# A change to a kernel

A Trainium2 kernel in raw Bass. Each change is traced through the code before it is run; then its result is given, and at the end why.

## The inputs

From the reference program:

~~~python
D_MODEL = 1024
BATCH = 1
SEQ = 256
DEPTH = 2
N_MIXERS = 2
N_GLA_LAYERS = (DEPTH + 1) // 2
N_SB_LAYERS = DEPTH // 2
D_FF = 2816
EPS = 1e-6
GLA_HEADS = 4
GLA_DK = D_MODEL // 2
GLA_DV = D_MODEL
GLA_HK = GLA_DK // GLA_HEADS
GLA_HV = GLA_DV // GLA_HEADS
GLA_GATE_RANK = 16
GLA_GATE_TAU = 16.0
GLA_CHUNK = 64
GLA_IN_COLS = GLA_DK + GLA_DK + GLA_DV + GLA_DV + GLA_GATE_RANK
SB_HEADS = 16
SB_HD = D_MODEL // SB_HEADS
SB_QBLOCK = 128
SB_IN_COLS = 3 * D_MODEL
DEPTH_2 = 1
N_META = 16
NORM_EPS = 1e-6
SSM_WIDTH = D_MODEL // 2
SSM_GROUP = 16
SSM_GROUPS = SSM_WIDTH // SSM_GROUP
SSM_STATE = 64
ML_WIDTH = D_MODEL
ML_HEADS = 4
ML_HEAD_DIM = ML_WIDTH // ML_HEADS
ML_CHUNK = 64
ML_CONV = 4
ML_QKV_BLOCK = 4
PEER_HEADS = 8
PEER_NKEYS = 128
PEER_EXPERTS = PEER_NKEYS * PEER_NKEYS
PEER_TOPK = 16
PEER_QDIM = 256
PEER_HALF = PEER_QDIM // 2
PEER_TOKEN_BLOCK = 256
IN_COLS = SSM_WIDTH + 2 * ML_WIDTH + 2 * D_MODEL
_drawn_inputs = setup_inputs
def setup_inputs(seed=0):
    out = dict(first_inputs(seed))
    for name, value in second_inputs(seed + 1).items():
        if name != "x":
            out[name + "_2"] = value
    return out
def setup_inputs(seed=0):
    import zlib
    import numpy as np
    out = dict(_drawn_inputs(seed))
    spreads = {}
    factors = {'ffn2_norm': 3.636,
     'gla_o_norm': 3.187,
     'ssm_a_re_2': 64.0,
     'ssm_a_im_2': 40.656,
     'ssm_log_dt_2': 42.64,
     'ssm_b_re_2': 51.456,
     'ssm_b_im_2': 51.44,
     'ssm_c_re_2': 53.32,
     'ssm_c_im_2': 53.64,
     'ssm_w_glu_2': 10.582,
     'ssm_b_glu_2': 178.587,
     'ml_conv_b_2': 3.092,
     'ml_norm_g_2': 4.697,
     'norm2_g_2': 5.113,
     'final_norm_g_2': 21.953,
     'ml_skip_2': 3.249}
    for name, (base, spread) in spreads.items():
        noise = np.random.default_rng([zlib.crc32(name.encode()), seed]).standard_normal(out[name].shape)
        drawn = base * np.exp(spread * noise) if base else spread * noise
        out[name] = __import__('jax').numpy.asarray(drawn.astype(out[name].dtype))
    for name, factor in factors.items():
        out[name] = (out[name] * factor).astype(out[name].dtype)
    return out
~~~

## The kernel

This version passes the check below. Parts that the changes do not touch are left out, as marked.

~~~python
from contextlib import ExitStack
import numpy as np
import concourse.bass as bass
from concourse import mybir
F32 = mybir.dt.float32
BF16 = mybir.dt.bfloat16
F32R = mybir.dt.float32r
U32 = mybir.dt.uint32
ACT = mybir.ActivationFunctionType
ALU = mybir.AluOpType
AX_X = mybir.AxisListType.X
P = 128
D = 1024
DC = D // P
SEQ = 256
META = 16
TOK = SEQ + META
# ... lines 18 to 21 left out
SB_H, SB_D = 16, 64
# ... lines 23 to 26 left out
S5_LAST = 128
S5_ANGLES = 10
ML_H, ML_D = 4, 256
# ... lines 30 to 35 stand in the diff
WARM = 20
ROUND = 12582912.0
RAW = 6
SPLIT = 4
BODY = 12
def packet_plan():
    at, n = {}, 0
# ... lines 43 to 48 left out
        at[name] = n
        n += count
    return at, n
AT, PACKETS = packet_plan()
SMALL = {}
# ... lines 54 to 61 left out
    SMALL[_name] = (_n, _width)
# ... lines 63 to 66 left out
class Counted:
    def __init__(self, sem):
        self.sem, self.n = sem, 0
    def __call__(self, ins):
        self.n += 1
        return ins.then_inc(self.sem, 1)
    def settle(self, eng):
        eng.wait_ge(self.sem, self.n)
class Arena:
    def __init__(self, tensor, width):
        self.t, self.at, self.width = tensor, 0, width
    def take(self, *dims):
        n = int(np.prod(dims))
        a = self.t[:, self.at:self.at + n]
        self.at += n
        assert self.at <= self.width, self.at
        if len(dims) == 2:
            a = a.rearrange("p (a b) -> p a b", b=dims[1])
        elif len(dims) == 3:
            a = a.rearrange("p (a b c) -> p a b c", b=dims[1], c=dims[2])
# ... lines 87 to 92 stand in the diff
    return ap.unsqueeze(1).to_broadcast([ap.shape[0], n, ap.shape[1]])
def raw_slot(k, n):
    return k.raw[:, n % RAW, :]
def parts_of(k, n):
    return k.split[:, n % SPLIT, 0, :], k.split[:, n % SPLIT, 1, :]
def wait_packet(k, pe, n):
    pe.wait_ge(k.lo_done, n + 1)
# ... lines 100 to 103 left out
def mm_packet(k, pe, n, out, t0=0, T=SEQ, kc=DC, col=0, chunks=None):
    hi, lo = (p.rearrange("p (c m) -> p c m", c=kc) for p in parts_of(k, n))
# ... lines 106 to 108 left out
        last = matmul3(pe, out, hi[:, c, col:col + 128], lo[:, c, col:col + 128],
                       k.xs[:, 0, c, t0:t0 + T], k.xs[:, 1, c, t0:t0 + T], c == 0, c == kc - 1)
    return last
def refill(k, act, n, i=None):
# ... lines 113 to 121 left out
    act.activation(parts_of(k, m)[0], raw_slot(k, m), ACT.Copy).then_inc(k.hi_done, 1)
def split(k, dve, c, src, t0=0, T=SEQ):
    k.dve(dve.tensor_copy(k.xs[:, 0, c, t0:t0 + T], src))
    k.dve.settle(dve)
    return dve.tensor_tensor(k.xs[:, 1, c, t0:t0 + T], src, k.xs[:, 0, c, t0:t0 + T].bitcast(F32), ALU.subtract)
def keep_warm(k, pe, count):
    for _ in range(count):
# ... lines 129 to 132 left out
    for other, sem in k.stage_sem.items():
# ... lines 134 to 153 left out
        last = pe.matmul(k.ps[:, 7, 0:T], k.ones, k.sq[:, c, 0:T], start=(c == 0), stop=(c == DC - 1))
# ... lines 155 to 168 left out
        last = pe.matmul(k.ps[:, 6, t:t + 1], k.rstd[0:1, t * P:(t + 1) * P], k.ones[0:1, 0:1], start=True, stop=True)
# ... lines 170 to 194 left out
        k.dve_tiles += engs.count("D")
# ... lines 196 to 199 left out
    def wait_emptied(self, pe, n):
        if self.engs[n] == "D":
            pe.wait_ge(self.k.dve_emptied, self.base[0] + self.engs[:n + 1].count("D"))
        else:
            pe.wait_ge(self.k.act_emptied, self.base[1] + self.engs[:n + 1].count("A"))
def setup(k, block):
    @block.scalar
    def _(act):
        act.wait_ge(k.x_in, 32)
    @block.vector
    def _(dve):
# ... lines 211 to 218 left out
    def _(pool):
# ... lines 220 to 225 left out
        k.pool(pool.iota(k.iota16, pattern=[[0, 16], [1, 16]], base=0, channel_multiplier=0,
                         allow_small_or_imprecise_dtypes=True))
# ... lines 228 to 244 left out
    def _(pool):
# ... lines 246 to 255 left out
def weights_in(k, block, wstream):
    @block.sync
    def _(sp):
# ... lines 259 to 273 left out
def low_parts(k, block, first, last):
    @block.gpsimd
    def _(pool):
        def one(n, i=None):
            pool.wait_ge(k.hi_done, n + 1 if i is None else i * BODY + (n + 1))
            hi, lo = parts_of(k, n)
            pool.tensor_tensor(lo, raw_slot(k, n), hi.bitcast(F32), ALU.subtract).then_inc(k.lo_done, 1)
        turns = (last - first) // BODY
        if turns > 1:
            with pool.Fori(0, turns) as i:
                for j in range(BODY):
                    one(first + j, i)
        for n in range(first + BODY * turns if turns > 1 else first, last):
            one(n)
def s5_functions(k, act, part):
    sm = k.small
# ... lines 290 to 296 left out
        act.activation(k.s5_half, k.s5_theta, ACT.Sin, scale=0.5).then_inc(k.s5_act, 1)
def s5_steps(k, dve):
    sm = k.small
# ... lines 300 to 305 left out
    def first():
# ... lines 307 to 432 left out
        def one(b, f, n_gate, n_up, first=False):
# ... lines 434 to 461 left out
        def half(w, b, n, wait, first=False):
            pe.wait_ge(k.lo_done, wait)
            hi, lo = (p.rearrange("p (c m) -> p c m", c=DC) for p in parts_of(k, n))
            for c in range(DC):
                if first:
                    pe.wait_ge(k.xl_ready, DC * e + c + 1)
                last = matmul3(pe, (gate_ps, up_ps)[w][b], hi[:, c, :], lo[:, c, :],
                               k.xs[:, 0, c, 0:SEQ], k.xs[:, 1, c, 0:SEQ], c == 0, c == DC - 1)
            last.then_inc(k.tile_done, 1)
# ... lines 471 to 500 left out
    tiles = Tiles(k, ["D"] * 8)
# ... lines 502 to 525 left out
        hi, lo = (p.rearrange("p (c m) -> p c m", c=2) for p in parts_of(k, n0 + j))
# ... lines 527 to 532 left out
def gated_linear_attention(k, block, gain):
    x = k.x[:, :, META:TOK]
    sm, ps = k.small, k.ps
    r, e0, cq = k.norms, k.early, k.turns
# ... lines 537 to 540 left out
    take = k.arena.take
    H, B, C = GLA_H, GLA_B, GLA_C
# ... lines 543 to 557 left out
    rms = take(H, SEQ)
    wlr = sm["w_lr"].rearrange("p (c m) -> p c m", c=DC)
    tiles = Tiles(k, ["D"] * 20)
    p0 = AT["gla_in"]
# ... lines 562 to 570 left out
        k.act(act.activation(az, az, ACT.Exp, scale=-1.0))
# ... lines 572 to 639 left out
        for half in range(2):
# ... lines 641 to 708 left out
        def tile(n):
            f = n if n < 8 else n - 4
            tiles.wait_free(pe, f)
            wait_packet(k, pe, p0 + n)
            mm_packet(k, pe, p0 + n, ps[:, f % 4, 0:SEQ], chunks=None if n else DC * e0).then_inc(k.tile_done, 1)
# ... lines 714 to 728 left out
        for half in range(2):
# ... lines 730 to 733 left out
        def scores(h):
            b = ps[:, 4 + h % 2, :]
            pe.wait_ge(k.gla_qk, 5 * (h + 1))
            if h >= 2:
                pe.wait_ge(k.gla_st, h - 1)
            q = lambda i: eq[:, h, C * i:C * (i + 1)]
            kk = lambda i, lo, n: ek[:, h, off[i] + lo:off[i] + lo + n]
            pe.matmul(b[0:C, 0:C], kk(0, 0, C), q(0), start=True, stop=True)
            pe.matmul(b[:, C:2 * C], kk(1, 0, P), q(1), start=True, stop=True)
            pe.matmul(b[:, 2 * C:3 * C], kk(2, 0, P), q(2), start=True, stop=True)
            pe.matmul(b[:, 3 * C:4 * C], kk(3, 0, P), q(3), start=True, stop=True)
            pe.matmul(b[0:C, 4 * C:5 * C], kk(2, P, C), q(2), start=True, stop=True)
            pe.matmul(b[:, 5 * C:6 * C], kk(3, P, P), q(3), start=True, stop=True).then_inc(k.gla_s, 1)
# ... lines 747 to 777 left out
    k.arena.at = mark
def stick_breaking(k, block, gain):
    x = k.x[:, :, META:TOK]
    ps = k.ps
    r, e0, cq = k.norms, k.early, k.turns
# ... lines 783 to 786 left out
    take = k.arena.take
    qs, ks = take(DC, SEQ), take(DC, SEQ)
    vt = take(2, D)
    ab, spl, w = take(2, 3 * P), take(2, 3 * P), take(2, 3 * P)
    tiles = Tiles(k, ["D"] * 20)
    p0 = AT["sb_in"]
    N3 = 3 * P
    diag = lambda a: a.rearrange("p (j t) -> p j t", j=3)[:, 0:3:2, :]
# ... lines 795 to 824 left out
        steps = list(s5_steps(k, dve))
        def beside(most):
            elements = 0
            while steps and elements < most:
                cost, step = steps.pop(0)
                step()
                k.dve.settle(dve)
                elements += cost + S5_STEP
# ... lines 833 to 846 left out
        for half in range(2):
# ... lines 848 to 888 left out
        for half in range(2):
# ... lines 890 to 925 left out
    k.arena.at = mark
# ... lines 927 to 950 left out
    for n, (sq, T, b) in enumerate(((k.sq, SEQ, 6), (k.sq_gf, TOK, 7))):
# ... lines 952 to 976 left out
    ps, sm = k.ps, k.small
# ... lines 978 to 981 left out
    take = k.arena.take
    k.sq_gf = take(DC, TOK)
    k.arena.at = mark
# ... lines 985 to 991 left out
    p0, pg, po = AT["w_in"], AT["s5_glu"], AT["s5_out"]
    tiles = Tiles(k, ["D"] * 36)
# ... lines 994 to 1103 left out
        def tile(n):
            if n == 3:
                pe.wait_ge(k.var_made, 1)
                pe.wait_ge(k.rms_ready, r + 1)
            tiles.wait_free(pe, n)
            wait_packet(k, pe, p0 + n)
            t0, T = (0, TOK) if n < 12 else (META, SEQ)
            mm_packet(k, pe, p0 + n, ps[:, bank[n % 4], 0:T], t0, T, chunks=None if n else DC * e0
                      ).then_inc(k.tile_done, 1)
# ... lines 1113 to 1159 left out
    k.arena.at = mark
# ... lines 1161 to 1171 left out
def block_diagonals(k, block):
    @block.gpsimd
    def _(pool):
        pool.wait_ge(k.s5_cu, S5_C)
        for m, name in enumerate(("wq", "wk", "wv")):
            for c in range(DC):
                w4 = k.small[name][:, 4 * c:4 * c + 4]
                last = pool.tensor_tensor(k.bd[:, m, c, :].rearrange("p (n j) -> p n j", j=4), bcast(w4, 32),
# ... lines 1180 to 1186 left out
def mlstm(k, block):
    ps, sm = k.ps, k.small
    mark = k.arena.at
    take = k.arena.take
    vt = take(3, D)
    k.arena.at = k.xc_end
# ... lines 1193 to 1205 left out
    old = k.small_all[:, SMALL["c_re"][0]:SMALL["b_im"][0] + SMALL["b_im"][1]]
    hsq = old[:, 0:4 * SEQ].rearrange("p (b t) -> p b t", b=2)
    em = old[:, 4 * SEQ:6 * SEQ].rearrange("p (b t) -> p b t", b=2)
    rms = old[:, 6 * SEQ:8 * SEQ].rearrange("p (b t) -> p b t", b=2)
# ... lines 1210 to 1214 left out
    def _(act):
# ... lines 1216 to 1248 left out
    def _(dve):
# ... lines 1250 to 1275 left out
        for s, (lo, n) in enumerate(spans):
            last = dve.tensor_copy(ccol[0:n, s, :], ps[0:n, 4, 16 * s:16 * s + ML_H])
        last.then_inc(k.ml_dve, 1)
        def weighted(h):
# ... lines 1280 to 1292 left out
            sc = ML_D ** -0.5
# ... lines 1294 to 1339 left out
    def _(pe):
# ... lines 1341 to 1361 left out
        for s, (lo, n) in enumerate(spans):
# ... lines 1363 to 1370 left out
        for s, (lo, n) in enumerate(spans):
# ... lines 1372 to 1381 left out
        def scores(h):
            q = lambda e, lo, hi: qkv[:, 0, 2 * h + e, lo:hi]
            kk = lambda e, s: qkv[:, 1, 2 * h + e, spans[s][0]:spans[s][0] + spans[s][1]]
            if h >= 1:
                pe.wait_ge(k.ml_sT, h)
            for e in range(2):
                pe.matmul(ps[:, 2, 0:SEQ], kk(e, 1), q(e, META, TOK), start=(e == 0), stop=(e == 1))
            for e in range(2):
                pe.matmul(ps[0:META, 2, SEQ:2 * SEQ], kk(e, 0), q(e, META, TOK), start=(e == 0), stop=(e == 1))
            for e in range(2):
                last = pe.matmul(ps[:, 3, 0:P], kk(e, 2), q(e, META + P, TOK), start=(e == 0), stop=(e == 1))
            last.then_inc(k.ml_s, 1)
# ... lines 1394 to 1419 left out
        for h in range(ML_H):
# ... lines 1421 to 1423 left out
            if h + 2 < ML_H:
                stab(h + 2)
            squares(h)
    k.act_tiles += 2 * DC
# ... lines 1428 to 1434 stand in the diff
    @block.tensor
    def _(pe):
        for n in range(8):
            tiles.wait_free(pe, n)
            wait_packet(k, pe, packet + n)
# ... lines 1440 to 1445 stand in the diff
    def _(dve):
        for n in range(8):
            dve.wait_ge(k.tile_done, packet + n + 1)
            g, s = k.sig[:, 16 + n, :], k.sig[:, 8 + n, :]
            dve.tensor_tensor(g, g, ps[:, n % 4, 0:SEQ], ALU.mult).then_inc(k.dve_emptied, 1)
        dve.wait_ge(k.dve_emptied, tiles.base[0] + 8)
        k.dve(dve.tensor_tensor(k.sig[:, 8:16, :], k.sig[:, 8:16, :], k.sig[:, 16:24, :], ALU.add))
        k.dve.settle(dve)
        for c in range(DC):
            split(k, dve, c, k.sig[:, 8 + c, :]).then_inc(k.mix_ready, 1)
# ... lines 1456 to 1462 stand in the diff
    k.early += 1
# ... lines 1464 to 1752 stand in the diff
def name_semaphores(k, sem):
    (k.lo_done, k.xl_ready, k.tile_done, k.hi_done, k.xh_ready, k.sq_ready, k.ss_ready,
     k.rms_ready, k.turned, k.col_ss, k.col_rms, k.dve_emptied, k.act_emptied, k.x_in,
     k.consts_made, k.small_in, k.gate_ready, k.silu_ready, k.up_made, k.h_made, k.h_high,
     k.h_ready, k.x_added, k.mix_ready, k.gains_made, k.eps_part, k.var_made, k.sig_made,
     k.rows_in, k.keys_in, k.stored) = (
        sem(n) for n in """lo_done xl_ready tile_done hi_done xh_ready sq_ready ss_ready rms_ready turned
# ... lines 1760 to 1762 left out
    (k.gla_dve, k.gla_act, k.gla_o, k.gla_sq, k.gla_s, k.gla_ss, k.gla_rms, k.gla_silu,
     k.gla_wlr, k.gla_pe, k.gla_lr, k.gla_qk, k.gla_st, k.gla_copied) = (
        sem(n) for n in """gla_dve gla_act gla_o gla_sq gla_s gla_ss gla_rms gla_silu gla_wlr gla_pe gla_lr
        gla_qk gla_st gla_copied""".split())
    (k.sb_z, k.sb_sp, k.sb_ln, k.sb_log, k.sb_av, k.sb_exp, k.sb_w) = (
        sem(n) for n in """sb_z sb_sp sb_ln sb_log sb_av sb_exp sb_w""".split())
    (k.s5_act, k.s5_er, k.s5_th, k.s5_h, k.s5_begun, k.s5_made, k.s5_y, k.s5_gelu, k.s5_sig,
     k.s5_bu, k.s5_bu_used, k.s5_cu, k.s5_ys, k.s5_yg) = (
        sem(n) for n in """s5_act s5_er s5_th s5_h s5_begun s5_made s5_y s5_gelu s5_sig s5_bu s5_bu_used s5_cu
        s5_ys s5_yg""".split())
    (k.ml_conv, k.ml_bd, k.ml_xc, k.ml_qkv, k.ml_gate, k.ml_act, k.ml_gf, k.ml_dve, k.ml_mb,
     k.ml_den, k.ml_exp, k.ml_hz, k.ml_ss, k.ml_s, k.ml_sq, k.ml_rms, k.ml_vcopied, k.ml_vt,
# ... lines 1775 to 1785 stand in the diff
        name_semaphores(k, lambda n: ctx.enter_context(nc.semaphore(n)))
        width = 32700
        k.arena = Arena(ctx.enter_context(nc.sbuf_tensor("arena", [P, width], F32)), width)
        k.raw = ctx.enter_context(nc.sbuf_tensor("raw", [P, RAW, D], F32))
        k.split = ctx.enter_context(nc.sbuf_tensor("split", [P, SPLIT, 2, D], F32R))
        k.xs = ctx.enter_context(nc.sbuf_tensor("xs", [P, 2, DC, TOK], F32R))
        k.h = ctx.enter_context(nc.sbuf_tensor("h", [P, 2, 2, SEQ], F32R))
        k.ps = ctx.enter_context(nc.psum_tensor("ps", [P, 8, 512], F32))
        k.zero_bf = ctx.enter_context(nc.sbuf_tensor("zero_bf", [P, 512], BF16))[:, :]
# ... lines 1795 to 1797 left out
        k.px_in = [ctx.enter_context(nc.semaphore(f"px_in{s}")) for s in range(PE_SLOTS)]
# ... lines 1799 to 1805 left out
        take = k.arena.take
        k.x = take(DC, TOK)
        k.small_all = take(SMALL_W)
        k.small = {n: k.small_all[:, a:a + w] for n, (a, w) in SMALL.items()}
# ... lines 1810 to 1816 stand in the diff
        k.s5_r, k.s5_sin, k.s5_cos, k.s5_cre, k.s5_cim = (take(S5_C) for _ in range(5))
        k.s5_dt, k.s5_ere, k.s5_theta, k.s5_half = (take(S5_C) for _ in range(4))
        k.s5_tmp = [take(S5_C) for _ in range(6)]
# ... lines 1820 to 1827 left out
        low = k.arena.at
        k.sq = take(DC, TOK)
        k.gate_t, k.gate_s = take(2, SEQ), take(2, SEQ)
        shared = k.arena.at
        block = ctx.enter_context(nc.Block())
# ... lines 1833 to 1841 left out
        k.arena.at = shared
# ... lines 1843 to 1854 left out
        k.arena.at = top
        if upto >= 6:
# ... lines 1857 to 1861 left out
            k.arena.at = k.bd_at = tables
            k.bd = take(3, DC, P)
            assert k.arena.at <= top
# ... lines 1865 to 1879 stand in the diff
            probe(k, block)
def lay_out(a):
    a = {n: np.asarray(v) for n, v in a.items()}
# ... lines 1883 to 1899 left out
    keys = a["peer_sub_keys_2"][0].reshape(16, PE_N, P).transpose(2, 0, 1)
# ... lines 1901 to 1925 left out
    small = {
# ... lines 1927 to 1939 left out
    for n, (_, w) in SMALL.items():
        assert small[n].shape == (P, w), (n, small[n].shape, w)
    tokens = lambda v: v.T.reshape(DC, P, -1).transpose(1, 0, 2)
    return {
        "wstream": wstream,
        "small": np.concatenate([small[n] for n in SMALL], 1),
# ... lines 1946 to 1952 stand in the diff
    from concourse.bass_utils import run_bass_kernel_spmd
    arrays = {n: np.ascontiguousarray(v) for n, v in lay_out(inputs).items()}
    nc = bacc.Bacc("TRN2", target_bir_lowering=False, num_devices=1)
    ins = {n: nc.dram_tensor(n, v.shape, mybir.dt.from_np(v.dtype), kind="ExternalInput").ap()
# ... lines 1957 to 1961 left out
~~~

## The check

Each version is built for the chip and then run in the instruction-level simulator with its race detector on. The run must end, and the outputs must be finite and agree with the reference within bounds. A version can fail by a data race, a semaphore race, a deadlock, NaN or inf, wrong values, a read of memory that it has not written, or a refusal by the build. The simulator fills memory that was never written with NaN and refuses most reads of bytes that still belong to an earlier tile. The race detector takes semaphore waits and drains, with what follows from them, as order. Queue order serves between TensorE's matmuls and transposes, except in the row-tile case below; on another engine it does not order a compute instruction's write after an earlier compute instruction's read, whatever the distance. It also counts as data races, when nothing orders them, two engines on one PSUM bank and 32-partition quadrant, reads included; two matmuls from different row tiles of one tiling mode into one bank and quadrant; and two Pool instructions in which different Q7 cores both read or both write the same 16 partitions, the cores being counted from each operand's start partition. A wait on an engine's compute instruction covers its earlier compute instructions. Most reads of SBUF or PSUM bytes last written under another tensor's name are refused, padding included.

## Change 1, to the kernel above

~~~diff
--- before.py
+++ after.py
@@ -30,6 +30,9 @@
 PE_H, PE_K, PE_N = 8, 16, 128
 HK = PE_H * PE_K
 PE_SLOTS = 8
+PE_EXP_AT = 5
+PE_LOW_FIRST = 8
+SLOTS_BESIDE = (0, 0, 0, 0, 1, 3, 5, 7)
 EPS = 1e-6
 EXP_AND_LN = "natural_log_exp_and_others"
 TWO_PI = 2 * np.pi
@@ -87,6 +90,8 @@
         elif len(dims) == 4:
             a = a.rearrange("p (a b c d) -> p a b c d", b=dims[1], c=dims[2], d=dims[3])
         return a
+def bcast_rows(ap, i):
+    return ap[:, i * D:(i + 1) * D].to_broadcast([P, D])
 def spread(ap, n):
     return ap.unsqueeze(2).to_broadcast([ap.shape[0], ap.shape[1], n])
 def bcast(ap, n):
@@ -1428,7 +1433,7 @@
     k.mixes += 2 * ML_H
     all_end(k, block)
     k.arena.at = mark
-def mix_out(k, block):
+def mix_out(k, block, ins):
     tiles = Tiles(k, ["D"] * 8)
     packet = AT["ml_out"]
     ps = k.ps
@@ -1440,6 +1445,8 @@
             mm_packet(k, pe, packet + n, ps[:, n % 4, 0:SEQ]).then_inc(k.tile_done, 1)
     @block.scalar
     def _(act):
+        act.dma_start(k.peer_gain, bcast_rows(ins["rows"], 0)).then_inc(k.rows_in, 16)
+        act.dma_start(k.peer_keys, ins["keys"]).then_inc(k.keys_in, 16)
         for n in range(8):
             refill(k, act, packet + n)
     @block.vector
@@ -1456,7 +1463,7 @@
     k.mixes += DC
     add_projection(k, block, AT["w_out"], k.mix_ready, k.mixes)
 def peer(k, block, gain, ins, out):
-    ps, sm = k.ps, k.small
+    ps = k.ps
     x = k.x[:, :, META:TOK]
     r, e0, cq = k.norms, k.early, k.columns
     k.norms += 1
@@ -1464,289 +1471,268 @@
     k.columns += 1
     take = k.arena.take
     NS = PE_SLOTS
-    turns = HK // NS
-    rows_at = k.arena.at
-    k.sq = take(DC, TOK)
-    qT, keys = take(16, SEQ), take(16, PE_N)
-    rows = k.arena.t[:, rows_at:rows_at + NS * D].rearrange("p (s m) -> p s m", s=NS)
-    k.arena.at = max(k.arena.at, rows_at + NS * D)
-    sc1, sc0 = take(16, P), take(16, P)
-    sc = (sc0, sc1)
-    acc = sc0.rearrange("p a b -> p (a b)").rearrange("p (t m) -> p t m", t=2)
-    xt, ht, gain_all = k.raw[:, 0:2, :], k.raw[:, 2:4, :], k.raw[:, 4:6, :]
-    wk, cand = take(4, 256), take(4, 256)
-    val, idx, idf = take(16, PE_K), take(16, PE_K).bitcast(U32), take(16, PE_K)
-    cv, ci = take(PE_H, PE_K), take(PE_H, PE_K).bitcast(U32)
-    v16, i16 = take(2, PE_K), take(2, PE_K).bitcast(U32)
-    ab, abf, sel = take(2, HK).bitcast(U32), take(2, HK), take(2, HK)
-    one = take(HK, PE_K)
-    gain_rows = one.rearrange("p a b -> p (a b)")[0:1, :]
-    nm = take(PE_H)
-    expert = take(4 * HK + NS).bitcast(U32)
-    gate, acts = take(2, HK), take(2, HK)
-    ids = take(2, NS).bitcast(U32)
-    dots, w8 = take(2, NS), take(NS)
-    ssq, rms = take(2), take(2)
+    GROUPS = 2 * PE_H
+    SLOTS = GROUPS * PE_K
     p0 = AT["peer_q"]
     tiles = Tiles(k, ["A"] * 16)
-    hp = lambda a: a.rearrange("p h k -> p (h k)")
+    keys, gain_row = k.peer_keys, k.peer_gain
+    ring = [take(2 * D) for _ in range(NS - 2)]
+    k.sq = take(DC, TOK)
+    old = SMALL["c_re"][0]
+    assert SMALL["b_im"][0] + SMALL["b_im"][1] - old == 2 * D
+    ring.append(k.small_all[:, old:old + 2 * D])
+    ring.append(k.sq.rearrange("p c t -> p (c t)")[:, 0:2 * D])
+    qT, sc = take(4, SEQ), take(2, PE_H, 2 * PE_N)
+    ht = (take(D), k.raw[:, 0, :])
+    wk, cand = take(2, PE_N), take(2 * PE_N)
+    wc = wk.rearrange("p a b -> p (a b)")
+    val, idx, idf = take(2, PE_K), take(2, PE_K).bitcast(U32), take(2, PE_K)
+    cv, ci = take(PE_K), take(PE_K).bitcast(U32)
+    ab, abf, sel = take(2, PE_K).bitcast(U32), take(2, PE_K), take(2, PE_K)
+    one = k.head_all
+    gate, total = take(2, PE_K), take(2)
+    ids = take(2, PE_K).bitcast(U32)
+    dots, acts, w = take(2, PE_K), take(2, PE_K), take(2, PE_K)
+    diag = take(4, P)
+    ssq, rms = take(2), take(2)
+    last_row, res, sqs = k.raw[:, 1, :], k.raw[:, 2:4, :], k.raw[:, 4, :]
+    banks = ((6, 8), (0, 2))
+    flat = lambda a: a.rearrange("p a b -> p (a b)")
+    def acc(t):
+        return ps[:, banks[t][0]:banks[t][1], :]
     @block.scalar
     def _(act):
-        act.dma_start(gain_rows, ins["rows"]).then_inc(k.rows_in, 16)
-        act.dma_start(keys, ins["keys"]).then_inc(k.keys_in, 16)
         norm_act(k, act, None, x, gain)
         columns_act(k, act, cq)
-        def scores(n):
-            act.wait_ge(k.pr_s, n + 1)
-            act.activation(sc[n % 2][:, 4 * (n // 2):4 * (n // 2) + 4, :], ps[:, 4 + n % 4, :].rearrange("p (a b) -> p a b", a=4),
-                           ACT.Copy, scale=k.rcol[:, n % 2:n % 2 + 1]).then_inc(k.pr_sc, 1)
-        for n in range(16):
+        def tile(n):
             refill(k, act, p0 + n)
             act.wait_ge(k.tile_done, p0 + n + 1)
-            act.activation(qT[:, n, :], ps[:, n % 4, 0:SEQ], ACT.Copy).then_inc(k.act_emptied, 1)
-            if n == 0:
+            if n >= 4:
+                act.wait_ge(k.pr_s, (n - 4) // 2 + 1)
+            act.activation(qT[:, n % 4, :], ps[:, n % 4, 0:SEQ], ACT.Copy).then_inc(k.act_emptied, 1)
+        def scores(h):
+            act.wait_ge(k.pr_s, h + 1)
+            if h == 0:
                 act.wait_ge(k.pr_rcol, 1)
-            if n >= 5 and n % 4 == 1:
-                scores((n - 5) // 2)
-                scores((n - 5) // 2 + 1)
-        scores(6)
-        scores(7)
-        act.wait_ge(k.lo_done, PACKETS)
-        for n in range(4):
-            act.wait_ge(k.pr_t, n + 1)
-            act.activation(xt[:, n // 2, (n % 2) * 512:(n % 2 + 1) * 512], ps[:, n, :], ACT.Copy).then_inc(k.pr_tc, 1)
-        for i in range(2):
-            act.wait_ge(k.pr_gl, i + 1)
-            act.activation(gain_all[:, i, :].rearrange("p (a b) -> p a b", a=2), ps[:, 2 * i:2 * i + 2, :], ACT.Copy
-                           ).then_inc(k.pr_ga, 1)
-        def exponentials(t):
-            act.wait_ge(k.pr_g, t + 1)
-            act.activation(gate[:, t, :], gate[:, t, :], ACT.Exp).then_inc(k.pr_e, 1)
-        def gelu(t):
-            act.preload_act_table(ACT.Gelu_apprx_tanh)
-            act.wait_ge(k.px_dots, turns * (t + 1))
-            act.activation(acts[:, t, :], acts[:, t, :], ACT.Gelu_apprx_tanh).then_inc(k.px_gelu, 1)
+            for t in range(2):
+                act.activation(sc[:, t, h, :], ps[:, 4 + h % 2, t * 256:(t + 1) * 256], ACT.Copy,
+                               scale=k.rcol[:, t:t + 1]).then_inc(k.pr_sc, 1)
+        def exponentials(g):
+            act.wait_ge(k.pr_g, g + 1)
+            act.activation(gate[:, g % 2, :], gate[:, g % 2, :], ACT.Exp, accum_out=total[:, g % 2:g % 2 + 1]
+                           ).then_inc(k.pr_e, 1)
+        def slot(n):
+            g, b, s = n // PE_K, (n // PE_K) % 2, n % PE_K
+            act.wait_ge(k.px_dot, n + 1)
+            k.act(act.activation(acts[:, b, s:s + 1], dots[:, b, s:s + 1], ACT.Gelu_apprx_tanh))
+            if s == 0:
+                act.wait_ge(k.pr_gate, g + 1)
+            k.act.settle(act)
+            k.act(act.activation(w[:, b, s:s + 1], acts[:, b, s:s + 1], ACT.Copy, scale=gate[:, b, s:s + 1]))
+            if n >= 4:
+                act.wait_ge(k.px_free, n - 3)
+            k.act.settle(act)
+            act.activation(diag[:, n % 4, :], k.ident, ACT.Copy, scale=w[:, b, s:s + 1]).then_inc(k.px_diag, 1)
         def finish(t):
-            act.wait_ge(k.px_acc, t + 1)
-            k.act(act.activation(ht[:, t, :], acc[:, t, :], ACT.Square, accum_out=ssq[:, t:t + 1]))
+            act.wait_ge(k.px_free, (t + 1) * SLOTS // 2)
+            k.act(act.activation(sqs.rearrange("p (a b) -> p a b", a=2), acc(t), ACT.Square, accum_out=ssq[:, t:t + 1]))
             k.act.settle(act)
             act.activation(rms[:, t:t + 1], ssq[:, t:t + 1], ACT.Sqrt, bias=k.eps, scale=1.0 / D).then_inc(k.px_rms, 1)
+        def store(t):
             act.wait_ge(k.px_out, t + 1)
-            act.dma_start(out[t * P:(t + 1) * P, :], acc[:, t, :]).then_inc(k.stored, 16)
-        exponentials(0)
-        gelu(0)
-        exponentials(1)
-        finish(0)
-        gelu(1)
+            act.dma_start(out[t * P:(t + 1) * P, :], res[:, t, :]).then_inc(k.stored, 16)
+        done = 0
+        for h in range(PE_H):
+            tile(2 * h)
+            tile(2 * h + 1)
+            scores(h)
+            if h == 2:
+                exponentials(0)
+            while done < SLOTS_BESIDE[h]:
+                slot(done)
+                done += 1
+        act.wait_ge(k.lo_done, PACKETS)
+        act.dma_start(last_row, bcast_rows(ins["rows"], 1)).then_inc(k.rows_in, 16)
+        for n in range(done, SLOTS):
+            g, s = n // PE_K, n % PE_K
+            slot(n)
+            if s == PE_EXP_AT and g + 1 < GROUPS:
+                exponentials(g + 1)
+            if g == PE_H and s == 3:
+                finish(0)
+            if g == PE_H and s == 7:
+                store(0)
         finish(1)
+        store(1)
         act.wait_ge(k.stored, 32)
     @block.tensor
     def _(pe):
-        def scores(j):
-            for t in range(2):
-                n = 2 * j + t
-                if n >= 4:
-                    pe.wait_ge(k.pr_sc, n - 3)
-                for i in range(4):
-                    hi = 4 * j + i
-                    last = pe.matmul(ps[:, 4 + n % 4, i * P:(i + 1) * P], qT[:, hi, t * P:(t + 1) * P], keys[:, hi, :],
-                                     start=True, stop=True)
-                last.then_inc(k.pr_s, 1)
-        for n in range(16):
+        def tile(n):
             tiles.wait_free(pe, n)
             wait_packet(k, pe, p0 + n)
             mm_packet(k, pe, p0 + n, ps[:, n % 4, 0:SEQ], chunks=None if n else DC * e0).then_inc(k.tile_done, 1)
-            if n == 0:
+        def scores(h):
+            tiles.wait_emptied(pe, 2 * h + 1)
+            if h >= 2:
+                pe.wait_ge(k.pr_sc, 2 * (h - 1))
+            for t in range(2):
+                for i in range(2):
+                    last = pe.matmul(ps[:, 4 + h % 2, t * 256 + i * P:t * 256 + (i + 1) * P],
+                                     qT[:, (2 * h + i) % 4, t * P:(t + 1) * P], keys[:, 2 * h + i, :],
+                                     start=True, stop=True)
+            last.then_inc(k.pr_s, 1)
+        def turn(t, first):
+            for c in range(DC):
+                last = pe.transpose(ps[:, first + c // 4, (c % 4) * P:(c % 4 + 1) * P],
+                                    x[:, c, t * P:(t + 1) * P], k.ident)
+            last.then_inc(k.pr_t, 1)
+        def begin(t):
+            for b in range(*banks[t]):
+                pe.matmul(ps[:, b, :], k.zero_bf[:, 0:P], k.zero_bf, start=True, stop=False, skip_group_check=True)
+            for c in range(DC):
+                pe.matmul(ps[:, banks[t][0] + c // 4, (c % 4) * P:(c % 4 + 1) * P], x[:, c, t * P:(t + 1) * P], k.ident,
+                          start=False, stop=False, skip_group_check=True)
+        def slot(n):
+            pe.wait_ge(k.px_diag, n + 1)
+            t = n // (SLOTS // 2)
+            for i in range(2):
+                last = pe.matmul(ps[:, banks[t][0] + i, :], diag[:, n % 4, :], ring[n % NS][:, D + i * 512:D + (i + 1) * 512],
+                                 start=False, stop=n % (SLOTS // 2) == SLOTS // 2 - 1, skip_group_check=True)
+            last.then_inc(k.px_free, 1)
+        done = 0
+        for h in range(PE_H):
+            tile(2 * h)
+            if h == 0:
                 pe.wait_ge(k.sq_ready, 2 * r + 2)
                 columns_pe(k, pe, cq)
-            if n >= 4 and n % 4 == 0:
-                if n == 4:
-                    pe.wait_ge(k.col_rms, cq + 1)
-                    pe.wait_ge(k.keys_in, 16)
-                tiles.wait_emptied(pe, n - 1)
-                scores(n // 4 - 1)
+            tile(2 * h + 1)
+            if h == 0:
+                pe.wait_ge(k.col_rms, cq + 1)
+                pe.wait_ge(k.keys_in, 16)
+                turn(0, 6)
+            scores(h)
+            if h == 3:
+                pe.wait_ge(k.pr_ht, 1)
+                begin(0)
+            while done < SLOTS_BESIDE[h]:
+                slot(done)
+                done += 1
         tiles.wait_emptied(pe, 15)
-        scores(3)
-        for n in range(4):
-            t, half = n // 2, n % 2
-            for i in range(4):
-                last = pe.transpose(ps[:, n, i * P:(i + 1) * P], x[:, 4 * half + i, t * P:(t + 1) * P], k.ident)
-            last.then_inc(k.pr_t, 1)
-        pe.wait_ge(k.rows_in, 16)
-        for g in range(2):
-            pe.wait_ge(k.pr_tc, 2 * g + 2)
-            for i in range(2):
-                last = pe.matmul(ps[:, 2 * g + i, :], k.ones[0:1, :], gain_rows[:, g * D + i * 512:g * D + (i + 1) * 512],
-                                 start=True, stop=True)
-            last.then_inc(k.pr_gl, 1)
+        turn(1, 2)
+        begin(1)
+        for n in range(done, SLOTS):
+            slot(n)
     @block.gpsimd
     def _(pool):
-        for ph in range(4):
-            tab = (ins["u_tab"], ins["v_tab"])[ph % 2]
-            with pool.Fori(0, turns // 2) as i:
-                for half in range(2):
-                    pool.wait_ge(k.px_ids, i * 2 + (turns * ph + half + 1))
-                    for s in range(NS):
-                        pool.wait_ge(k.px_free, i * (2 * NS) + (NS * (turns * ph + half) + s + 1))
-                        pool.sem_inc(k.px_go, 1)
-                        pool.indirect_dma_start(rows[:, s, :], None, tab,
-                                                bass.IndirectOffsetOnAxis(ap=ids[:, half, s:s + 1], axis=0)
-                                                ).then_inc(k.px_in[s], 16)
+        def low(n):
+            pool.wait_ge(k.hi_done, n + 1)
+            hi, lo = parts_of(k, n)
+            pool.tensor_tensor(lo, raw_slot(k, n), hi.bitcast(F32), ALU.subtract).then_inc(k.lo_done, 1)
+        packet = p0 + PE_LOW_FIRST
+        for n in range(SLOTS):
+            g, b, s = n // PE_K, (n // PE_K) % 2, n % PE_K
+            if s == 0:
+                pool.wait_ge(k.px_ids, g + 1)
+            if n == NS - 1:
+                pool.wait_ge(k.pr_sqdone, 1)
+            if n >= NS:
+                pool.wait_ge(k.px_free, n - NS + 1)
+            pool.indirect_dma_start(ring[n % NS], None, ins["uv_tab"],
+                                    bass.IndirectOffsetOnAxis(ap=ids[:, b, s:s + 1], axis=0)
+                                    ).then_inc(k.px_in[n % NS], 16)
+            while packet < PACKETS and packet - p0 - PE_LOW_FIRST < n:
+                low(packet)
+                packet += 1
     @block.vector
     def _(dve):
         norm_low(k, dve, e0, x, gain)
         columns_dve(k, dve, cq, k.pr_rcol)
-        k.dve(dve.memset(expert[:, 4 * HK:], 0))
-        def run(i):
-            k.dve(i)
+        def hidden(t, first):
+            dve.wait_ge(k.pr_t, t + 1)
+            if t:
+                dve.wait_ge(k.lo_done, PACKETS)
+            dve.scalar_tensor_tensor(out=ht[t].rearrange("p (a b) -> p a b", a=2), in0=ps[:, first:first + 2, :],
+                                     scalar=k.rcol[:, t:t + 1], in1=gain_row.rearrange("p (a b) -> p a b", a=2),
+                                     op0=ALU.mult, op1=ALU.mult).then_inc(k.pr_ht, 1)
+        def route(g):
+            t, h, b = g // PE_H, g % PE_H, g % 2
+            half = lambda i: sc[:, t, h, i * PE_N:(i + 1) * PE_N]
+            scratch = lambda i: wk[:, i, :]
+            e = gate[:, b, :]
+            a16 = flat(abf)
+            done = lambda i: k.dve(i)
+            def both(step):
+                for i in range(2):
+                    done(step(i))
+            def waits_scores():
+                dve.wait_ge(k.pr_sc, 2 * h + 2)
+                both(lambda i: dve.max(val[:, i, 0:8], half(i)))
+            def apart():
+                if g >= 2:
+                    dve.wait_ge(k.px_diag, PE_K * (g - 1))
+                dve.tensor_scalar(e, cv, cv[:, 0:1], None, ALU.subtract).then_inc(k.pr_g, 1)
+            def summed():
+                dve.wait_ge(k.pr_e, g + 1)
+                done(dve.reciprocal(total[:, b:b + 1], total[:, b:b + 1]))
+            yield waits_scores
+            yield lambda: both(lambda i: dve.match_replace(scratch(i), val[:, i, 0:8], half(i), -3e38))
+            yield lambda: both(lambda i: dve.max(val[:, i, 8:16], scratch(i)))
+            yield lambda: done(dve.tensor_tensor(cand.rearrange("p (a b) -> p a b", a=16), spread(val[:, 0:1, :].rearrange("p a b -> p (a b)"), 16),
+                                                 bcast(val[:, 1, :], 16), ALU.add))
+            yield lambda: both(lambda i: dve.max_index(idx[:, i, 0:8], val[:, i, 0:8], half(i)))
+            yield lambda: both(lambda i: dve.max_index(idx[:, i, 8:16], val[:, i, 8:16], scratch(i)))
+            yield lambda: (done(dve.max(cv[:, 0:8], cand)), done(dve.tensor_copy(flat(idf), flat(idx))))
+            yield lambda: done(dve.match_replace(wc, cv[:, 0:8], cand, -3e38))
+            yield lambda: (done(dve.max(cv[:, 8:16], wc)), done(dve.max_index(ci[:, 0:8], cv[:, 0:8], cand)))
+            yield apart
+            yield lambda: done(dve.max_index(ci[:, 8:16], cv[:, 8:16], wc))
+            yield lambda: (done(dve.tensor_scalar(ab[:, 0, :], ci, 4, None, ALU.logical_shift_right)),
+                           done(dve.tensor_scalar(ab[:, 1, :], ci, 15, None, ALU.bitwise_and)))
+            yield lambda: done(dve.tensor_copy(a16, flat(ab)))
+            yield lambda: done(dve.tensor_tensor(one, spread(a16, 16), bcast(k.iota16[:, 0, :], 2 * PE_K), ALU.is_equal))
+            yield lambda: done(dve.tensor_tensor(
+                one.rearrange("p (i a) b -> p i a b", i=2), one.rearrange("p (i a) b -> p i a b", i=2),
+                idf.unsqueeze(2).to_broadcast([P, 2, 16, 16]), ALU.mult))
+            yield lambda: done(dve.tensor_reduce(flat(sel), one, AX_X, ALU.add))
+            yield lambda: done(dve.scalar_tensor_tensor(out=sel[:, 0, :], in0=sel[:, 0, :], scalar=float(PE_N),
+                                                        in1=sel[:, 1, :], op0=ALU.mult, op1=ALU.add))
+            yield lambda: dve.tensor_copy(ids[:, b, :], sel[:, 0, :]).then_inc(k.px_ids, 1)
+            yield summed
+            yield lambda: dve.tensor_scalar(e, e, total[:, b:b + 1], None, ALU.mult).then_inc(k.pr_gate, 1)
+        def run(step):
+            if step is not None:
+                step()
+                k.dve.settle(dve)
+        def dot(n):
+            t, b, s = n // (SLOTS // 2), (n // PE_K) % 2, n % PE_K
+            dve.wait_ge(k.px_in[n % NS], 16 * (n // NS + 1))
+            u = ring[n % NS][:, 0:D]
+            dve.tensor_tensor_reduce(u, u, ht[t], 1.0, 0.0, ALU.mult, ALU.add, dots[:, b, s:s + 1]
+                                     ).then_inc(k.px_dot, 1)
+        def finish(t):
+            dve.wait_ge(k.rows_in, 32)
+            dve.wait_ge(k.px_rms, t + 1)
+            k.dve(dve.reciprocal(rms[:, t:t + 1], rms[:, t:t + 1]))
             k.dve.settle(dve)
-        def top16_steps(values, scratch, v, ix):
-            return (lambda: dve.max(v[:, 0:8], values),
-                    lambda: dve.max_index(ix[:, 0:8], v[:, 0:8], values),
-                    lambda: dve.match_replace(scratch, v[:, 0:8], values, -3e38),
-                    lambda: dve.max(v[:, 8:16], scratch),
-                    lambda: dve.max_index(ix[:, 8:16], v[:, 8:16], scratch))
-        def candidates(out, first, second):
-            return dve.tensor_tensor(out.rearrange("p (a b) -> p a b", a=16), spread(first, 16), bcast(second, 16), ALU.add)
-        def together(lists):
-            for step in zip(*lists):
-                for s in step:
-                    k.dve(s())
-                k.dve.settle(dve)
-        def choose(t):
-            g = gate[:, t, :].rearrange("p (h k) -> p h k", h=PE_H)
-            f2 = idf.rearrange("p (h i) k -> p h i k", i=2)
-            one4 = one.rearrange("p (h a) b -> p h a b", h=PE_H)
-            def apart():
-                dve.tensor_tensor(g, cv, cv[:, :, 0:1].to_broadcast([P, PE_H, PE_K]), ALU.subtract).then_inc(k.pr_g, 1)
-            def picked(i, h):
-                return lambda: k.dve(dve.tensor_tensor(one4[:, h:h + 4], one4[:, h:h + 4],
-                                                       f2[:, h:h + 4, i, :].unsqueeze(2).to_broadcast([P, 4, 16, 16]), ALU.mult))
-            def summed():
-                dve.wait_ge(k.pr_e, t + 1)
-                k.dve(dve.tensor_reduce(nm, g, AX_X, ALU.add))
-            yield apart
-            yield lambda: k.dve(dve.tensor_copy(idf, idx))
-            yield lambda: k.dve(dve.tensor_scalar(ab[:, 0, :], hp(ci), 4, None, ALU.logical_shift_right))
-            yield lambda: k.dve(dve.tensor_scalar(ab[:, 1, :], hp(ci), 15, None, ALU.bitwise_and))
-            yield lambda: k.dve(dve.tensor_copy(abf, ab))
-            for i in range(2):
-                for lo in (0, HK // 2):
-                    yield lambda i=i, lo=lo: k.dve(dve.tensor_tensor(
-                        one[:, lo:lo + HK // 2, :], spread(abf[:, i, lo:lo + HK // 2], 16),
-                        bcast(k.iota16[:, 0, :], HK // 2), ALU.is_equal))
-                for h in (0, 4):
-                    yield picked(i, h)
-                for lo in (0, HK // 2):
-                    yield lambda i=i, lo=lo: k.dve(dve.tensor_reduce(
-                        sel[:, i, lo:lo + HK // 2], one[:, lo:lo + HK // 2, :], AX_X, ALU.add))
-            yield lambda: k.dve(dve.scalar_tensor_tensor(out=sel[:, 0, :], in0=sel[:, 0, :], scalar=float(PE_N),
-                                                         in1=sel[:, 1, :], op0=ALU.mult, op1=ALU.add))
-            for ph in (2 * t, 2 * t + 1):
-                yield lambda ph=ph: k.dve(dve.tensor_copy(expert[:, ph * HK:(ph + 1) * HK], sel[:, 0, :]))
-            yield lambda: k.dve(dve.scalar_tensor_tensor(out=ht[:, t, :], in0=xt[:, t, :], scalar=k.rcol[:, t:t + 1],
-                                                         in1=gain_all[:, 0, :], op0=ALU.mult, op1=ALU.mult))
-            yield summed
-            yield lambda: k.dve(dve.reciprocal(nm, nm))
-            yield lambda: k.dve(dve.tensor_tensor(g, g, spread(nm, PE_K), ALU.mult))
-        for j in range(4):
-            dve.wait_ge(k.pr_sc, 2 * j + 1)
-            together([top16_steps(sc0[:, n, :], wk[:, n % 4, 0:P], val[:, n, :], idx[:, n, :])
-                      for n in range(4 * j, 4 * j + 4)])
-            for h in (2 * j, 2 * j + 1):
-                k.dve(candidates(cand[:, h % 2, :], val[:, 2 * h, :], val[:, 2 * h + 1, :]))
-            k.dve.settle(dve)
-            together([top16_steps(cand[:, h % 2, :], wk[:, h % 2, :], cv[:, h, :], ci[:, h, :])
-                      for h in (2 * j, 2 * j + 1)])
-        dve.wait_ge(k.pr_ga, 2)
-        for step in choose(0):
-            step()
-            k.dve.settle(dve)
-        dve.wait_ge(k.pr_sc, 8)
-        for s in range(NS):
-            dve.memset(dots[:, 0, s:s + 1], 0.0).then_inc(k.px_free, 1)
-        dve.tensor_copy(ids[:, 0, :], expert[:, 0:NS]).then_inc(k.px_ids, 1)
-        dve.memset(dots[:, 1, 0:1], 0.0).then_inc(k.px_route, 1)
-        flat = lambda a: a.rearrange("p a b -> p (a b)")
-        def sub_key(n):
-            here = cand[:, 0, 0:P]
-            return (lambda: dve.tensor_copy(here, flat(sc1)[:, bass.ds(n * PE_N, PE_N)]),
-                    *top16_steps(here, wk[:, 0, 0:P], v16[:, 0, :], i16[:, 0, :]),
-                    lambda: dve.tensor_copy(flat(val)[:, bass.ds(n * PE_K, PE_K)], v16[:, 0, :]),
-                    lambda: dve.tensor_copy(flat(idx)[:, bass.ds(n * PE_K, PE_K)], i16[:, 0, :]))
-        def head(h):
-            return (lambda: candidates(cand[:, 0, :], flat(val)[:, bass.ds(h * (2 * PE_K), PE_K)],
-                                       flat(val)[:, bass.ds(h * (2 * PE_K) + PE_K, PE_K)]),
-                    *top16_steps(cand[:, 0, :], wk[:, 0, :], v16[:, 0, :], i16[:, 0, :]),
-                    lambda: dve.tensor_copy(flat(cv)[:, bass.ds(h * PE_K, PE_K)], v16[:, 0, :]),
-                    lambda: dve.tensor_copy(flat(ci)[:, bass.ds(h * PE_K, PE_K)], i16[:, 0, :]))
-        def turn(ph, i, half, beside=None, done=0, plain=()):
-            t, for_v = ph // 2, ph % 2
-            used = lambda n: i * (2 * NS) + (NS * (turns * ph + half + 1) + n)
-            steps = beside(i * 2 + half) if beside else ()
-            dve.tensor_copy(ids[:, 1 - half, :], expert[:, bass.ds(i * (2 * NS) + (ph * HK + (half + 1) * NS), NS)]
-                            ).then_inc(k.px_ids, 1)
-            if for_v:
-                dve.tensor_copy(w8, acts[:, t, bass.ds(i * (2 * NS) + half * NS, NS)]).then_inc(k.px_w, 1)
-                dve.wait_ge(k.px_w, i * 2 + (t * turns + half + 1))
-            for s in range(NS):
-                dve.wait_ge(k.px_in[s], i * 32 + 16 * (ph * turns + half + 1))
-                if for_v:
-                    if s:
-                        dve.wait_ge(k.px_free, used(s))
-                    dve.scalar_tensor_tensor(out=acc[:, t, :], in0=rows[:, s, :], scalar=w8[:, s:s + 1],
-                                             in1=acc[:, t, :], op0=ALU.mult, op1=ALU.add
-                                             ).then_inc(k.px_free, 1)
-                else:
-                    dve.tensor_tensor_reduce(rows[:, s, :], rows[:, s, :], ht[:, t, :], 1.0, 0.0, ALU.mult, ALU.add,
-                                             dots[:, half, s:s + 1]).then_inc(k.px_free, 1)
-                if steps:
-                    dve.wait_ge(k.px_route, i * (2 * NS) + (done + NS * half + s + 1))
-                    dve.sem_inc(k.px_step, 1)
-                    steps[s]().then_inc(k.px_route, 1)
-                for step in plain[s:s + 1]:
-                    k.dve.settle(dve)
-                    step()
-            dve.wait_ge(k.px_free, used(NS))
-            if not for_v:
-                dve.tensor_copy(acts[:, t, bass.ds(i * (2 * NS) + half * NS, NS)], dots[:, half, :]).then_inc(k.px_dots, 1)
-        def phase(ph, first, last, **kw):
-            with dve.Fori(first, last) as i:
-                for half in range(2):
-                    turn(ph, i, half, **kw)
-        def weights(t):
-            dve.wait_ge(k.px_gelu, t + 1)
-            k.dve(dve.tensor_tensor(acts[:, t, :], acts[:, t, :], gate[:, t, :], ALU.mult))
-            k.dve(dve.memset(acc[:, t, :], 0.0))
-            k.dve.settle(dve)
-        def residual(t):
-            dve.tensor_tensor(acc[:, t, :], acc[:, t, :], xt[:, t, :], ALU.add).then_inc(k.px_acc, 1)
-        def finish(t):
-            dve.wait_ge(k.px_rms, t + 1)
-            run(dve.reciprocal(rms[:, t:t + 1], rms[:, t:t + 1]))
-            dve.scalar_tensor_tensor(out=acc[:, t, :], in0=acc[:, t, :], scalar=rms[:, t:t + 1],
-                                     in1=gain_all[:, 1, :], op0=ALU.mult, op1=ALU.mult).then_inc(k.px_out, 1)
-        n = turns // 2
-        phase(0, 0, n, beside=sub_key)
-        weights(0)
-        phase(1, 0, PE_H // 2, beside=head, done=NS * 16)
-        dve.wait_ge(k.px_route, NS * (16 + PE_H) + 1)
-        steps = list(choose(1))
-        long = -(-len(steps) // (2 * NS))
-        for i in range(PE_H // 2, PE_H // 2 + long):
-            for half in range(2):
-                at = ((i - PE_H // 2) * 2 + half) * NS
-                turn(1, i, half, plain=steps[at:at + NS])
-        k.dve.settle(dve)
-        phase(1, PE_H // 2 + long, n)
-        residual(0)
-        for half in range(2):
-            turn(2, 0, half)
-        finish(0)
-        phase(2, 1, n)
-        weights(1)
-        phase(3, 0, n)
-        residual(1)
+            dve.scalar_tensor_tensor(out=res[:, t, :].rearrange("p (a b) -> p a b", a=2), in0=acc(t), scalar=rms[:, t:t + 1],
+                                     in1=last_row.rearrange("p (a b) -> p a b", a=2), op0=ALU.mult, op1=ALU.mult
+                                     ).then_inc(k.px_out, 1)
+        dve.wait_ge(k.rows_in, 16)
+        hidden(0, 6)
+        dve.wait_ge(k.col_rms, cq + 1)
+        dve.engine_nop().then_inc(k.pr_sqdone, 1)
+        for step in route(0):
+            run(step)
+        for g in range(GROUPS):
+            steps = list(route(g + 1)) if g + 1 < GROUPS else []
+            for s in range(PE_K):
+                dot(g * PE_K + s)
+                for step in steps[2 * s:2 * s + 2] if s < PE_K - 1 else steps[2 * s:]:
+                    run(step)
+                if g == PE_H - 1 and s == 8:
+                    hidden(1, 2)
+                if g == PE_H and s == 5:
+                    finish(0)
         finish(1)
 class Shared:
     pass
@@ -1775,11 +1761,10 @@
      k.ml_vtc, k.ml_cc, k.ml_num, k.ml_sT) = (
         sem(n) for n in """ml_conv ml_bd ml_xc ml_qkv ml_gate ml_act ml_gf ml_dve ml_mb ml_den ml_exp ml_hz
         ml_ss ml_s ml_sq ml_rms ml_vcopied ml_vt ml_vtc ml_cc ml_num ml_sT""".split())
-    (k.pr_s, k.pr_sc, k.pr_rcol, k.pr_t, k.pr_tc, k.pr_g, k.pr_gl, k.pr_ga, k.pr_e) = (
-        sem(n) for n in """pr_s pr_sc pr_rcol pr_t pr_tc pr_g pr_gl pr_ga pr_e""".split())
-    (k.px_dots, k.px_gelu, k.px_acc, k.px_rms, k.px_out, k.px_ids, k.px_free, k.px_go,
-     k.px_route, k.px_w, k.px_step) = (
-        sem(n) for n in """px_dots px_gelu px_acc px_rms px_out px_ids px_free px_go px_route px_w px_step""".split())
+    (k.pr_s, k.pr_sc, k.pr_rcol, k.pr_t, k.pr_ht, k.pr_g, k.pr_e, k.pr_gate, k.pr_sqdone) = (
+        sem(n) for n in """pr_s pr_sc pr_rcol pr_t pr_ht pr_g pr_e pr_gate pr_sqdone""".split())
+    (k.px_dot, k.px_diag, k.px_free, k.px_ids, k.px_rms, k.px_out) = (
+        sem(n) for n in """px_dot px_diag px_free px_ids px_rms px_out""".split())
 def build_program(nc, ins, out, upto=99, probe=None):
     with ExitStack() as ctx:
         k = Shared()
@@ -1810,7 +1795,9 @@
         k.rms, k.rstd, k.rcol = take(TOK), take(TOK), take(2)
         k.ones, k.neg_ones, k.ident = take(P), take(P), take(P)
         k.keep_ge, k.keep_gt, k.neg_tri = take(P), take(P), take(P)
-        k.head_row, k.block4 = take(ML_H, P)[0:ML_H], take(32)
+        k.head_all = take(2 * PE_K, PE_K)
+        k.head_row = k.head_all.rearrange("p a b -> p (a b)").rearrange("p (h j) -> p h j", h=ML_H)[0:ML_H]
+        k.block4 = take(32)
         k.iota16 = take(16, 16)
         k.eps, k.eps_eps, k.one_col, k.both_gains = take(1), take(1), take(1), take(DC)
         k.ones_row = take(TOK)
@@ -1865,15 +1852,16 @@
             k.arena.at, k.arena.width = tables, top
             input_and_states(k, block, GAIN["final"], GAIN["norm1"])
             block_diagonals(k, block)
-            low_parts(k, block, AT["s5_out"] + 2, PACKETS)
+            low_parts(k, block, AT["s5_out"] + 2, AT["peer_q"] + PE_LOW_FIRST)
         if upto >= 7:
             k.arena.at, k.arena.width = low, top + 4 * TOK
             mlstm(k, block)
             k.arena.width = width
+        k.arena.at = low
+        k.peer_keys, k.peer_gain = take(16, PE_N), take(D)
         if upto >= 8:
-            mix_out(k, block)
+            mix_out(k, block, ins)
         if upto >= 9:
-            k.arena.at = low
             peer(k, block, GAIN["norm2"], ins, out)
         else:
             all_end(k, block)
@@ -1946,7 +1934,7 @@
         "xT": tokens(a["x"][0]), "metaT": tokens(a["meta_tokens_2"]),
         "w_gk2": a["gla_w_gk2"][0], "b_if": a["ml_b_if_2"][0].reshape(2 * ML_H, 1),
         "keys": keys, "rows": np.concatenate([a["norm2_g_2"][0], a["final_norm_g_2"]]).reshape(1, 2 * D),
-        "u_tab": a["peer_u_2"][0], "v_tab": a["peer_v_2"][0],
+        "uv_tab": np.concatenate([a["peer_u_2"][0], a["peer_v_2"][0]], 1),
     }
 def kernel(**inputs):
     import concourse.bacc as bacc
~~~

### Trace

1. Hunks in order.
- Constants: `PE_EXP_AT = 5`, `PE_LOW_FIRST = 8`, `SLOTS_BESIDE = (0, 0, 0, 0, 1, 3, 5, 7)`.
- `bcast_rows`: a DRAM row broadcast to [128, 1024].
- `mix_out`: two DMAs on the scalar queue into `k.peer_gain` and `k.peer_keys`, on `rows_in` and `keys_in`.
- `peer`: rewritten. It has an 8-slot ring of 2·D rows, PSUM accumulation in banks 6–7 and 0–1, scores in 4–5, and 16 groups of 16 slots. Among its semaphores are `pr_g`, `pr_e`, `pr_gate`, `pr_ht`, `pr_sqdone`, `px_dot`, `px_diag`, `px_free`, `px_ids`.
- Semaphore names: old ones dropped, new ones made.
- `head_all` replaces the storage of `head_row`.
- `low_parts` now stops at `AT["peer_q"] + 8`; keys and gain are taken at `low`.
- Input `uv_tab` replaces `u_tab` and `v_tab`.

2. Do the early loads overwrite live data? Keys take 16·128 = 2048 floats and gain 1024, so 3072 from `low`. In `mlstm`, `vt = take(3, D)` is also 3072 floats, placed at `mark`, which is `low` there. `mlstm` closes with `all_end(k, block)` before `mix_out` starts. The body of `all_end` is left out, as are the places of `k.sig` and the stage vectors, so the printed lines show no overlap.

3. Space in `peer`, in floats from `low`: 3072 + ring 12288 + sq 2176 + qT 1024 + sc 4096 + ht 1024 + wk and cand 512 + small tiles 386 + diag 512 + ssq and rms 4 = 25094. The width is 32700, so `low` must be at most 7606. `SMALL_W` and lines 1820–1827 are left out, so the total cannot be formed. `head_all` is 32·16 = 512, equal to the old 4·128.

4. Who now makes the low parts of packets p0+8 to p0+15? Pool runs `while packet < PACKETS and packet - p0 - PE_LOW_FIRST < n`. At n=0 the test 0 < 0 fails. At n=1 it makes p0+8, at n=2 p0+9, and at n=8 p0+15. Can this block PE?
- Besides the `hi_done` waits of the low parts made between the gathers, slots 0–6 need only `px_ids` ≥ 1. That comes from step 17 of `route(0)`, which needs head 0's scores and nothing from later packets.
- Slot 7 needs `pr_sqdone`, which DVE raises before `route(0)`.
- Slot 8 needs `px_free` ≥ 1. PE gives it at h=4, where `SLOTS_BESIDE[4]` = 1, ahead of tile 15 at h=7.
No cycle arises here.

5. Ring reuse: may the gather at n=8 overwrite slot 0 early? Pool runs `pool.wait_ge(k.px_free, n - NS + 1)`, so px_free ≥ 1, raised by the last matmul of `slot(0)`. That matmul waited `px_diag` ≥ 1, which Act raised after `px_dot` ≥ 1, so the DVE read and in-place write of the u half are covered too. `diag[:, n % 4, :]` is guarded by `px_free` ≥ n−3, meaning slot n−4 is consumed.

6. PSUM: `turn(0, 6)` writes banks 6 and 7 after `col_rms`. `hidden(0, 6)` reads them after `pr_t` 1. `begin(0)` rewrites them after `pr_ht` 1. For t=1, `turn(1, 2)` and `begin(1)` follow `tiles.wait_emptied(pe, 15)`, by which Act has read banks 0–3. `begin` clears with one start matmul on each bank, then everything accumulates with `start=False`; the Trainium skill's PSUM page says a first_mm matmul clears the bank's written bits in the quadrants it writes, so later adds land on the zero product. The ordering closes.

7. First group on the route side. `apart` for g=0 raises `pr_g` to 1. Act calls `exponentials(0)` at h=2, after scores(2), and `pr_e` becomes 1. `summed` waits `k.pr_e, g + 1` = 1 and passes; the last step raises `pr_gate` to 1. Heads 0–2 use packets p0 to p0+5, which `low_parts` makes. DVE then starts `dot(0)`.

8. Who runs the exponentials for g=1? The calls in Act are:
- `if h == 2: exponentials(0)`
- in the trailing loop, `if s == PE_EXP_AT and g + 1 < GROUPS: exponentials(g + 1)`.
The second call for g=0 needs n=5. The heads loop has `while done < SLOTS_BESIDE[h]: slot(done); done += 1`: h=4 runs slot 0, h=5 slots 1–2, h=6 slots 3–4, h=7 slots 5–6. That inner loop has no `exponentials` call. `done` is 7, and the trailing loop is `range(7, 256)`. For g=0, s runs 7 to 15 and is never 5. The first hit is n=21, with g=1, s=5, which calls `exponentials(2)`. So `exponentials(1)` is never issued.

9. Does something else raise `pr_e`? Its only increment is `.then_inc(k.pr_e, 1)` inside `exponentials`. After `exponentials(0)` it stays at 1 until n=21.

10. Follow DVE. `route(1)` yields 20 steps: indices 0–8 up to the second max, 9 `apart`, 10–16 the index work, 17 ids, 18 `summed`, 19 the gate. In group 0, `steps[2 * s:2 * s + 2]` runs two after each dot. After `dot(9)` (s=9) come steps 18 and 19. Step 18 waits `pr_e` ≥ 2 while it is 1. DVE is stopped there, having raised `px_dot` to 10.

11. Can Act still reach n=21? `slot(n)` waits `px_dot` ≥ n+1. Slots 7, 8 and 9 pass with 8, 9 and 10. Slot 10 waits for 11, which only `dot(10)` on the stopped DVE raises. Act stops at slot 10. PE stops in `slot(10)` waiting `px_diag` 11. Pool issues gathers up to n=17, where it needs `px_free` 10 and has it, except that n=16 first asks `px_ids` ≥ 2, raised at step 17 of `route(1)`. It then waits at n=18 for `px_free` 11. Every engine waits on another for good, whatever the schedule.

12. Could the count still be met at a lower trip? `SLOTS_BESIDE[7]` = 7 is a fixed Python constant, so the skip of n=5 happens at build time, with no alternate branch.

13. Other places, briefly. `gate[:, b, :]` is rewritten by `apart` for g≥2 only after `px_diag` ≥ 16·(g−1), which covers group g−2. `head_all` as `one` is written in full by the `is_equal` step before it is read. `last_row`, `res` and `sqs` reuse raw slots after `lo_done` ≥ PACKETS, or after waits that follow it. Each `scalar_tensor_tensor` that reads PSUM has only one tensor input there, which the skill's PSUM page allows.

14. Weighing. The certain fault is the missing `exponentials(1)`: DVE waits for `pr_e` 2 and Act waits for `px_dot` 11. No race found comes before it, and the space sum is open but shows no overflow. The forecast is a deadlock in the first group of `peer`, at slot 10.

Verdict before the run: it deadlocks (chance of passing: 3 in 100).

### Result

The version deadlocked.

~~~text
DeadlockException: Deadlock detected!
simulate(): machine quiescent with 44 timeline(s) still parked — deadlock:
  core 0 I-10005: parked on SemWait { wait: SyncWait { sync_type: semaphore, id: 197, ant_name: Some("px_dot"), wait_mode: sem_ge_imm, wait_value: Some(11), wait_reg: None }, receive_overhead_ns: 8 }
  core 0 I-12338: parked on SemWait { wait: SyncWait { sync_type: semaphore, id: 198, ant_name: Some("px_diag"), wait_mode: sem_ge_imm, wait_value: Some(11), wait_reg: None }, receive_overhead_ns: 29 }
[cut]
~~~

## Trying a fix

Steps 8 to 11 found it: `px_dot` 11 is Act's wait in slot 10, `px_diag` 11 is PE's, and the cut list hides the rest. A repair can issue `exponentials(1)` after slot 5, inside the loop over heads where that slot runs.

~~~diff
--- before.py
+++ after.py
@@ -1551,4 +1551,6 @@
             while done < SLOTS_BESIDE[h]:
                 slot(done)
+                if done == PE_EXP_AT:
+                    exponentials(1)
                 done += 1
         act.wait_ge(k.lo_done, PACKETS)
~~~

At h=7 Act now calls `exponentials(1)` after slot 5. Its wait for `pr_g` 2 is met by `apart` of `route(1)`, run after `dot(4)`, so `pr_e` reaches 2 before `summed` needs it after `dot(9)`. Later groups keep their calls, and no buffer changes. The risk is a fault past slot 10 that the deadlock hid, or a missing wait between `columns_dve` and the read of `k.rcol` in `hidden`, whose helper is left out. Passing is likelier than not. Chance of passing: 73 in 100.

The patched version passed the check.

The run confirms that the deadlock is gone and that no second fault hid behind it in the check; the patched version was not run on a chip. The patch cures the fault. It adds only the missing call and keeps the whole change. The forecast also feared a missing wait before the read of `k.rcol`; no failure of that kind showed in the check, and since the helper `columns_dve` is left out, the printed lines do not show whether such a wait is there.

## Why change 1 failed

The rule comes from the code: a wait whose increment is never issued cannot end. Before the change, `exponentials(0)` and `exponentials(1)` stood as plain calls outside any loop, one for each value of t, so no split of a loop could drop one. The Trainium skill's page on debugging hangs lists unsatisfiable semaphore waits as a cause, so a chip would hang too (not run).

The trace in hindsight. The forecast was right. Step 8 decided it: `range(7, 256)` begins after n=5, and "`exponentials(1)` is never issued". A recount of the slots, the 20 route steps and the 25094 floats agrees with the code.

Steps 2 and 3 rested on left-out lines: the body of `all_end`, `SMALL_W` and the place of `k.sig`. The printed failure left those doubts open; the patched version, which adds only the call, shows that they cause no failure in the check.

To carry over. When a loop is split so that its first trips run elsewhere, check that every side action tied to one index of the old range is also issued for the trips that moved, and follow the wait that needs it.
